# A change to a kernel

A Trainium2 kernel in raw Bass. Each change is traced through the code before it is run; then its result is given, and at the end why.

## The inputs

From the reference program:

~~~python
D_MODEL = 1024
BATCH = 1
SEQ = 1024
DEPTH = 1
RET_HEADS = 4
RET_HEAD_DIM = D_MODEL // 2 // RET_HEADS
RET_WIDTH = RET_HEADS * RET_HEAD_DIM
RET_CHUNK = 128
DN_HEADS = 4
DN_HEAD_DIM = D_MODEL // 2 // DN_HEADS
DN_WIDTH = DN_HEADS * DN_HEAD_DIM
DN_CHUNK = 64
CONV_WIDTH = 4
ROPE_THETA = 10000.0
N_GROUPS = 4
EXPERTS_PER_GROUP = 8
N_EXPERTS = N_GROUPS * EXPERTS_PER_GROUP
TOP_K = 2
D_EXPERT = D_MODEL // 2
N_MOD = 6
NORM_EPS = 1e-6
IN_COLS = 4 * RET_WIDTH + 4 * DN_WIDTH + 2 * DN_HEADS
GRID_W = 64
NA_HEAD_DIM = 64
NA_WIDTH = D_MODEL // 2
NA_HEADS = NA_WIDTH // NA_HEAD_DIM
NA_KH = 8
NA_KW = 16
GLA_HEADS = 4
GLA_VAL_WIDTH = D_MODEL - NA_WIDTH
GLA_DV = GLA_VAL_WIDTH // GLA_HEADS
GLA_DK = GLA_DV // 2
GLA_KEY_WIDTH = GLA_HEADS * GLA_DK
GLA_GATE_RANK = 16
GLA_GATE_NORM = 16.0
GLA_CHUNK = 64
D_MIX = NA_WIDTH + GLA_VAL_WIDTH
D_FF = 4 * D_MODEL
D_IN = sum(IN_SPLITS)
EPS = 1e-6
_drawn_inputs = setup_inputs
def setup_inputs(seed=0):
    out = dict(first_inputs(seed))
    for name, value in second_inputs(seed + 1).items():
        if name != "x":
            out[name + "_2"] = value
    return out
def setup_inputs(seed=0):
    import zlib
    import numpy as np
    out = dict(_drawn_inputs(seed))
    spreads = {}
    factors = {'dn_norm_w': 3.976,
     'norm2_w': 2.831,
     'b_group': 3.707,
     'b_expert': 5.624,
     'final_norm_w': 4.217,
     'ln_mix_g_2': 3.141,
     'na_rpb_2': 143.125,
     'gla_gate_bias_fwd_2': 4.309,
     'gla_gate_bias_bwd_2': 4.503,
     'gla_norm_g_2': 20.675,
     'ln_ff_g_2': 10.845,
     'ln_final_g_2': 21.625}
    for name, (base, spread) in spreads.items():
        noise = np.random.default_rng([zlib.crc32(name.encode()), seed]).standard_normal(out[name].shape)
        drawn = base * np.exp(spread * noise) if base else spread * noise
        out[name] = __import__('jax').numpy.asarray(drawn.astype(out[name].dtype))
    for name, factor in factors.items():
        out[name] = (out[name] * factor).astype(out[name].dtype)
    return out
~~~

## The kernel

This version passes the check below. Parts that the changes do not touch are left out, as marked.

~~~python
import itertools
import math
from collections import namedtuple
from contextlib import ExitStack
import numpy as np
import concourse.bass as bass
from concourse import mybir
F32 = mybir.dt.float32
I32 = mybir.dt.int32
U32 = mybir.dt.uint32
ALU = mybir.AluOpType
ACT = mybir.ActivationFunctionType
AX = mybir.AxisListType
ds = bass.ds
P = 128
T = 1024
D = 1024
NT = T // P
NK = D // P
# ... lines 20 to 25 left out
DC = 64
GROUPS, PER_GROUP = 4, 8
NE = GROUPS * PER_GROUP
DE = D // 2
FULLS = 2 * T // (P // 2 + 1)
BLOCKS = FULLS + NE // 2
ROWS, W = 16, 64
KH, KW = 8, 16
NAH, NAD = 8, 64
DK, DV = 64, 128
DFF = 4 * D
# ... lines 37 to 42 left out
KEPT = 6 * P + 2 + 8 + W
EARLY_AT, TABLES_AT, A_AT, N_AT, U_AT = 3584, 11136, 11904, 11904 + 32 * KB, 11904 + 64 * KB
def shape_constants():
# ... lines 46 to 54 left out
    c["behind"] = same & (j > i[None, :])
# ... lines 56 to 58 left out
    q = i % W
    start = np.clip(q - KW // 2, 0, W - KW)[:, None]
    k = np.arange(W)[None, :]
# ... lines 62 to 78 left out
        m.inc = (sem, step)
# ... lines 80 to 83 left out
    def up(self):
        self.made += 1
        return Mark(self.sem, self.made * self.step, self.step)
# ... lines 87 to 90 left out
class Program:
    def __init__(self, nc, ctx, io):
        self.nc, self.ctx, self.io, self.signals, self.named = nc, ctx, io, {}, {}
# ... lines 94 to 106 left out
    def on(self, names, loads="", gathers="", way=""):
        names, loads, gathers = names.split(), loads.split(), gathers.split()
        made = [self.flag(n + way) for n in names] + [self.flag(n + way, 16) for n in loads] + [self.flag(n + way, 16, new=True) for n in gathers]
        return namedtuple("Signals", names + loads + gathers)(*made)
    def retire(self, signals):
        for signal in signals:
            self.signals.pop(signal.name)
            if not signal.alone:
                self.spare[signal.step].append(signal)
    def area(self, name, shape, dtype=F32):
        self.named[name] = self.named.get(name, 0) + 1
        return self.nc.sbuf_tensor(f"{name}_{self.named[name]}", list(shape), dtype)
# ... lines 119 to 131 stand in the diff
        self.k, self.ctx = k, ExitStack()
    def __enter__(self):
        return self
    def __call__(self, name, *shape, dt=F32):
        return self.ctx.enter_context(self.k.area(name, shape, dt))
    def __exit__(self, *failed):
        self.ctx.close()
def wide(ap, axis, n):
    shape = list(ap.shape)
    shape.insert(axis, n)
    return ap.unsqueeze(axis).broadcast_to(shape)
# ... lines 143 to 164 left out
def transposes(k, bank, src, n=4):
# ... lines 166 to 177 left out
def front_areas(k):
    f = front_at
    return Front(k.at("x_first", f(32), P, NT, D), [k.at(f"xn_first{n}", f(84 + 4 * n), P, D) for n in range(2)], k.at("x_scrap", f(92), P, D), k.at("ss_first", f(96), P, NT),
                 k.at("mod_acc", f(100), P, 6 * D), [k.at(f"wa{n}", f(124 + 8 * n), P, 2 * D) for n in range(RING)], k.at("cT", f(148), P, NK),
# ... lines 182 to 184 left out
def front(k, b, hT, affine, affine_rows, cols, gate2, ret_s, wz):
    s = k.on("acc_zero c_silu ada_step columns_made columns_out affine_ready squared eps_added rstd xn_ready turned_0 turned_1 half_0_out half_1_out projected "
             "rows_out_a rows_out_v angle_ready sine_made rest_made rest_out",
             "c_loaded pos_loaded ada_bias wa_0 wa_1 wa_2 x_got_0 x_got_1 x_got_2 x_got_3 w_0 w_1")
# ... lines 189 to 194 left out
    k.meet()
    k.retire(s)
def front_ada_load(k, s, b, q):
# ... lines 198 to 200 left out
    rows = k.io["w_ada"][q % NK * P:(q % NK + 1) * P, q // NK * 2 * D:(q // NK + 1) * 2 * D]
    k.nc.sync.dma_start(b.ring[n][:, :], rows).then_inc(*(s.wa_0, s.wa_1, s.wa_2)[n].up().inc)
def front_w_load(k, s, b, at):
    cols = k.io["w_in"][:, at * BANK:(at + 1) * BANK].rearrange("(k p) c -> p k c", p=P)
    k.nc.sync.dma_start(b.w[at % 2][:, :, :], cols).then_inc(*(s.w_0, s.w_1)[at % 2].up().inc)
def front_sync(k, s, b):
    sy, io = k.nc.sync, k.io
# ... lines 208 to 213 left out
    for n, got in enumerate((s.x_got_0, s.x_got_1, s.x_got_2, s.x_got_3)):
        rows = io["x"][2 * n * P:2 * (n + 1) * P, :].rearrange("(m p) c -> p m c", p=P)
        sy.dma_start(b.x[:, 2 * n:2 * (n + 1), :], rows).then_inc(*got.up().inc)
# ... lines 217 to 236 left out
def front_ada_vector(k, s, b, q):
# ... lines 238 to 243 left out
    part = b.acc[:, j * 2 * D:(j + 1) * 2 * D]
    v.scalar_tensor_tensor(part, b.ring[n][:, :], b.cT[:, q % NK:q % NK + 1], part, ALU.mult, ALU.add).then_inc(*s.ada_step.up().inc)
def front_vector(k, s, b, hT, affine, affine_rows, cols, gate2):
# ... lines 247 to 263 left out
    for at in range(4):
        for m in range(NT):
# ... lines 266 to 281 left out
            if at == 3 and m == 5:
                v.wait_ge(*s.rest_made(5))
                for n, dst in enumerate((b.gate1[0][:, :], b.gate1[1][:, :], gate2[:, 0:BANK], gate2[:, BANK:])):
                    v.tensor_copy(dst, k.bank[(5, 6, 7, 4)[n]][:, :]).then_inc(*V.up().inc)
# ... lines 286 to 293 left out
        src = k.bank[5 + 2 * (i % 2)][:, (f - 4) * P:(f - 3) * P]
# ... lines 295 to 299 left out
        src = k.bank[4 + 2 * (i % 2)][:, f * P:(f + 1) * P]
# ... lines 301 to 307 left out
def front_scalar(k, s, b, hT, affine):
# ... lines 309 to 314 left out
    for i in range(NT):
# ... lines 316 to 318 left out
        a.activation(b.scrap[:, :], b.x[:, i, :], ACT.Square, scale=D ** -0.5, accum_out=b.ss[:, i:i + 1]).then_inc(*s.squared.up().inc)
# ... lines 320 to 341 left out
def front_columns(k, b, bank, parts):
    for n, j in enumerate(parts):
        for f in range(NK):
            at = j * D + f * P
            t = k.nc.tensor.matmul(bank[:, n * NK + f:n * NK + f + 1], b.acc[:, at:at + P], k.c("ones")[:, 0:1], start=True, stop=True)
    return t
def front_tensor(k, s, b, hT):
# ... lines 349 to 354 left out
    for at in range(4):
        pe.wait_ge(*(s.w_0, s.w_1)[at % 2](at // 2 + 1))
# ... lines 357 to 370 left out
def front_rest(k, s, b, n):
    pe = k.nc.tensor
    if n == 0:
        pe.wait_ge(*s.ada_step(3 * NK))
        front_columns(k, b, k.bank[4], (3, 4))
        for j in range(2 * NK):
            at = (3 + j // NK) * D + j % NK
            t = pe.matmul(k.bank[4][:, 2 * NK + j:2 * NK + j + 1], b.acc[:, at:at + D - j % NK:NK], k.c("ones")[:, 0:1], start=True, stop=True)
# ... lines 379 to 381 left out
    for at, bank in (((2 * D, 5), (2 * D + BANK, 6), (5 * D, 7)), ((5 * D + BANK, 4),))[n]:
        pe.matmul(k.bank[bank][:, :], k.c("ones"), b.acc[:, at:at + BANK], start=True, stop=True).then_inc(*s.rest_made.up().inc)
def rotary_vector(k, s, b):
# ... lines 385 to 396 left out
    v.tensor_tensor(ang, wide(b.posf[:, :], 2, DH // 2), wide(k.c("inv_freq"), 1, NT), ALU.mult).then_inc(*V.up().inc)
# ... lines 398 to 404 left out
        src = ang
# ... lines 406 to 408 left out
            src = red
        v.wait_ge(*V.now())
        v.tensor_scalar(red, red, turn * two_pi, np.pi, ALU.add, ALU.min).then_inc(*V.up().inc)
        v.wait_ge(*V.now())
        v.tensor_scalar(red, red, -np.pi, None, ALU.max).then_inc(*s.angle_ready.up().inc)
Retention = namedtuple("Retention", "qk qkT t1 kw sT o ss state")
# ... lines 415 to 421 stand in the diff
def retention(k, s, f, hT, retT, z, wz, y_rows, rpb_rows, conv_s, conv_b):
    at = lambda name, kb, n: [k.at(f"r_{name}{j}", front_at(kb) + j * n * 4, P, n) for j in range(2)]
    b = Retention(at("qk", 68, 2 * BANK), at("qkT", 76, 2 * BANK), at("t1", 84, 2 * BANK), at("kw", 92, BANK), at("sT", 96, BANK), at("o", 100, BANK),
                  [k.at(f"r_ss{j}", front_at(158.5) + 32 * j, P, RH) for j in range(2)], k.at("r_state", front_at(104), P, BANK))
    zero = k.at("zero", front_at(158), P, P)
    retention_sync(k, s, zero, y_rows, rpb_rows, conv_s, conv_b)
    retention_vector(k, s, b, f)
    retention_gpsimd(k, s, b, f, zero)
# ... lines 430 to 447 stand in the diff
    for m in range(NT):
        if m >= 2:
            pe.wait_ge(*s.z_out(m - 1))
        for f in range(NK):
            t = pe.matmul(k.bank[6 + m % 2][:, :], hT[:, f, m * P:(m + 1) * P], wz[:, f, :], start=f == 0, stop=f == NK - 1)
            if f == NK - 1:
# ... lines 454 to 462 left out
def retention_rows(b, f, n, i):
# ... lines 464 to 466 left out
    return x[:, :, 0, :], x[:, :, 1, :], y, t4, wide(f.cos[:, i, :], 1, 2 * RH), wide(f.sin[:, i, :], 1, 2 * RH)
# ... lines 468 to 470 left out
def retention_vector_tile(k, s, b, f, n):
# ... lines 472 to 474 left out
    for i in range(n, NT, 2):
# ... lines 476 to 487 left out
        v.tensor_tensor(heads(b.kw[n][:, :]), heads(b.qk[n][:, BANK:]), wide(k.c("ret_key"), 2, DH), ALU.mult).then_inc(*s.key_ready.up().inc)
# ... lines 489 to 503 left out
        v.tensor_tensor(heads(b.o[n][:, :]), heads(bank[1][:, :]), wide(k.c("ret_out"), 2, DH), ALU.mult).then_inc(*s.o_taken.up().inc)
# ... lines 505 to 518 left out
def retention_gpsimd(k, s, b, f, zero):
    g = k.nc.gpsimd
    g.memset(zero[:, :], 0.0).then_inc(*s.zeroed.up().inc)
# ... lines 522 to 556 left out
        src = bank[2][:, :].rearrange("p (h t) -> p h t", h=RH)
# ... lines 558 to 598 left out
def channels_load(k, s, wbuf, w, col0, n):
    cols = w[:, col0 + n * P:col0 + (n + 1) * P].rearrange("(k p) c -> p k c", p=P)
    k.nc.sync.dma_start(wbuf[n % 2][:, :, :], cols).then_inc(*(s.w_0, s.w_1)[n % 2].up().inc)
def channels_tensor(k, s, wbuf, xT, n, evacuated):
    pe = k.nc.tensor
    pe.wait_ge(*(s.w_0, s.w_1)[n % 2](n // 2 + 1))
# ... lines 605 to 610 left out
CONV_SIGNALS = ("ab_made ab_out ab_turned ab_taken a_ready neg_rate soft_part g_ready g_sums gcum_ready tail_ready g_exp beta_ready "
# ... lines 612 to 614 left out
def delta_conv_areas(k):
    f = front_at
    return Conv([k.at(f"w_qkv{n}", f(124 + 4 * n), P, NK, P) for n in range(2)], k.at("conv_w", f(132), P, 12, 4),
                [k.at(f"conv_raw{n}", f(48 + 4.25 * n), P, T + 3) for n in range(2)], [k.at(f"conv_out{n}", f(57 + 4 * n), P, T) for n in range(2)],
                k.at("w_ab", f(132.25), P, NK, 2 * RH), k.at("abT", f(65), P, T), [k.at(f"conv_sq{h}", f(69 + 2 * h), P, 4, P) for h in range(2)],
                k.at("conv_ss", f(73), P, 2 * RH, NT), k.at("ab", f(73.25), P, NT, 2 * RH), k.at("alog", f(132.75), P, RH), k.at("dt_bias", f(132.75) + 32, P, RH),
# ... lines 621 to 627 stand in the diff
    channels_load(k, s, b.wbuf, io["w_in"], 4 * BANK, 0)
    sy.dma_start(b.cw[:, :, :], io["conv"]).then_inc(*s.taps_loaded.up().inc)
    sy.dma_start(b.alog[:, :], spread(io["a_log"], RH)).then_inc(*s.a_log_loaded.up().inc)
    sy.dma_start(b.dtb[:, :], spread(io["dt_bias"], RH)).then_inc(*s.dt_loaded.up().inc)
# ... lines 632 to 655 stand in the diff
    for p in range(PAIRS):
        b3 = b.bias[:, p, :].rearrange("p (r c) -> p r c", c=W)
        g.tensor_tensor(b3, b3, wide(k.c("window"), 1, 2 * KH - 1), ALU.add).then_inc(*s.bias_ready.up().inc)
Conv = namedtuple("Conv", "wbuf cw raw conv wab abT sq ss ab alog dtb dnw u0 u1 u2 bias")
def thin_side(h, rows):
    return slice(h * P // 2, h * P // 2 + rows)
def thin_projection(k, w, xT, rows, bank):
    for f in range(NK):
        for h in range(2):
            t = k.nc.tensor.matmul(k.bank[bank + h][thin_side(h, rows), :], w[:, f, :], xT[:, f, h * BANK:(h + 1) * BANK], start=f == 0, stop=f == NK - 1)
    return t
def delta_conv_tensor(k, s, b, hT, d):
    pe = k.nc.tensor
    pe.wait_ge(*s.w_ab_loaded(1))
# ... lines 670 to 689 left out
            for h, out in enumerate((s.half_0_out, s.half_1_out)):
                if j >= 2:
                    pe.wait_ge(*out(j - 1))
                transposes(k, k.bank[4 + 2 * (j % 2) + h], b.conv[j % 2][:, h * BANK:(h + 1) * BANK]).then_inc(*s.channels_turned.up().inc)
def delta_conv_half(k, dtok, j, h):
# ... lines 695 to 703 stand in the diff
        a.activation(b.abT[side, h * BANK:(h + 1) * BANK], k.bank[h][side, :], ACT.Copy).then_inc(*s.ab_out.up().inc)
    a.wait_ge(*s.ab_taken(2))
    a.activation(d.beta[:, :, :], b.ab[:, :, RH:], ACT.Sigmoid).then_inc(*s.beta_ready.up().inc)
    a.wait_ge(*s.a_log_loaded(1))
    a.activation(b.alog[:, :], b.alog[:, :], ACT.Exp).then_inc(*s.neg_rate.up().inc)
    a.wait_ge(*s.a_ready(1))
    u = b.u1[:, :, :]
    a.activation(u, b.u0[:, :, :], ACT.Abs).then_inc(*A.up().inc)
    a.wait_ge(*A.now())
    a.activation(u, u, ACT.Exp, scale=-1.0).then_inc(*A.up().inc)
    a.wait_ge(*A.now())
    a.activation(u, u, ACT.Ln, bias=1.0).then_inc(*s.soft_part.up().inc)
    a.wait_ge(*s.front_zero(2))
    for n in range(13):
        if n:
            j = n - 1
            a.wait_ge(*s.channels_turned(2 * j + 1))
            a.activation(*delta_conv_half(k, dtok, j, 0), ACT.Copy).then_inc(*s.half_0_out.up().inc)
            if j < 2 * RH:
                for h, out in enumerate((s.half_0_out, s.half_1_out)):
                    a.wait_ge(*out(j + 1))
                    if j:
                        a.wait_ge(*s.summed(2 * (j - 1) + h + 1))
                    a.activation(b.sq[h][:, :, :], dtok[:, 4 * h:4 * h + 4, j * P:(j + 1) * P], ACT.Square).then_inc(*s.squared.up().inc)
        if n == 1:
            a.wait_ge(*s.tail_ready(1))
            a.activation(d.etail[:, :, :], b.u2[:, :, :], ACT.Exp).then_inc(*s.g_exp.up().inc)
            a.activation(d.gtot[:, :, :], gate_sums(k, 1), ACT.Exp).then_inc(*s.g_exp.up().inc)
        if n < 12:
            a.wait_ge(*s.projected(n + 1))
            if n >= 2:
                a.wait_ge(*s.taps_made(n - 1))
            for h in range(2):
                raw = b.raw[n % 2][:, 3 + h * BANK:3 + (h + 1) * BANK]
                a.activation(raw, k.bank[2 * (n % 2) + h][:, :], ACT.Copy).then_inc(*s.raw_ready.up().inc)
            a.wait_ge(*s.taps_made(n + 1))
            a.activation(b.conv[n % 2][:, :], b.conv[n % 2][:, :], ACT.Silu).then_inc(*s.conv_ready.up().inc)
def delta_conv_vector(k, s, b, dtok, d):
# ... lines 742 to 749 left out
    v.wait_ge(*s.dt_loaded(1))
    u = b.u0[:, :, :]
    v.tensor_tensor(u, b.ab[:, :, 0:RH], wide(b.dtb[:, :], 1, NT), ALU.add).then_inc(*s.a_ready.up().inc)
# ... lines 753 to 758 left out
    v.scalar_tensor_tensor(d.gl[:, :, :], u, -1.0, wide(b.alog[:, :], 1, NT), ALU.mult, ALU.mult).then_inc(*s.g_ready.up().inc)
    v.wait_ge(*s.taps_loaded(1))
    v.wait_ge(*s.front_zero(2))
    for n in range(13):
        if n:
            j = n - 1
            v.wait_ge(*s.channels_turned(2 * n))
            v.tensor_copy(*delta_conv_half(k, dtok, j, 1)).then_inc(*s.half_1_out.up().inc)
# ... lines 767 to 786 left out
def delta_conv_gpsimd(k, s, b, dtok, z, d):
    g = k.nc.gpsimd
    g.wait_ge(*s.dn_norm_loaded(1))
    for i in range(NT):
        zi = heads(z[:, i, :])
        g.tensor_tensor(zi, zi, wide(b.dnw[:, :], 1, RH), ALU.mult).then_inc(*k.G.up().inc)
    for j in range(12):
        rows = dtok[:, :, j * P:(j + 1) * P]
        if j < 2 * RH:
# ... lines 796 to 804 left out
            g.tensor_tensor(rows, rows, wide(ss, 2, P), ALU.mult).then_inc(*k.G.up().inc)
            if j == 2:
                near_bias_gpsimd(k, s, b)
        else:
# ... lines 809 to 812 left out
            g.tensor_tensor(rows, rows, d.beta[:, :, h:h + 1].broadcast_to([P, NT, P]), ALU.mult).then_inc(*k.G.up().inc)
# ... lines 814 to 820 left out
def delta(k, hT, dtok, z, d, deltaT, res_s, res_b):
# ... lines 822 to 825 left out
    one = k.on("zeroed state_ready")
    s = [k.on(DELTA_SIGNALS, way=f"_{n}") for n in range(STREAMS)]
# ... lines 828 to 830 left out
    interleave(*(delta_vector(k, one, s[n], tiles[n], d, dtok, z, state, n) for n in streams))
    interleave(*(delta_scalar(k, s[n], tiles[n], deltaT, n) for n in streams))
    interleave(*(delta_gpsimd(k, s[n], tiles[n], d, dtok, n) for n in streams))
    interleave(*(delta_tensor(k, one, s[n], tiles[n], dtok, state, n) for n in streams))
    k.meet()
# ... lines 836 to 843 left out
def delta_vector(k, one, s, b, d, dtok, z, state, n):
# ... lines 845 to 848 left out
    for c in range(NT // STREAMS):
# ... lines 850 to 871 left out
        v.tensor_tensor(heads(b.dec), heads(b.B), wide(k.c("level1"), 1, RH), ALU.mult).then_inc(*m.inc)
        v.wait_ge(*m)
        mu = s.U_ready.up()
        v.scalar_tensor_tensor(heads(U), heads(b.dec), -1.0, wide(k.c("ident"), 1, RH), ALU.mult, ALU.add).then_inc(*mu.inc)
# ... lines 876 to 878 left out
        v.scalar_tensor_tensor(heads(X), heads(bank[0][:, :]), -1.0, wide(k.c("ident"), 1, RH), ALU.mult, ALU.add).then_inc(*mx.inc)
# ... lines 880 to 894 left out
        v.tensor_tensor(R, dtok[:, i, 2 * BANK:], bank[1][:, :], ALU.subtract).then_inc(*s.R_ready.up().inc)
# ... lines 896 to 945 left out
        src = bank[0][:, :].rearrange("p (h t) -> p h t", h=RH)
        a.activation(deltaT[:, :, i * P:(i + 1) * P], src, ACT.Copy).then_inc(*s.mix_out.up().inc)
        yield
def delta_gpsimd(k, s, b, d, dtok, n):
# ... lines 950 to 952 left out
    for c in range(NT // STREAMS):
        i = STREAMS * c + n
        krow = dtok[:, i, BANK:2 * BANK]
        if c:
            g.wait_ge(*s.applied(2 * c))
        g.tensor_tensor(heads(b.gb), wide(k.c("until"), 1, RH), wide(d.gl[:, i, :], 2, P), ALU.mult).then_inc(*s.spread.up().inc)
        g.tensor_tensor(heads(b.kb), heads(krow), wide(d.beta[:, i, :], 2, DH), ALU.mult).then_inc(*s.spread.up().inc)
        yield from pause(4)
        g.wait_ge(*s.exps(2 * (c + 1)))
        g.tensor_tensor(heads(b.dec), heads(b.dec), wide(k.c("until"), 1, RH), ALU.mult).then_inc(*s.scaled.up().inc)
# ... lines 963 to 965 left out
        g.tensor_tensor(heads(krow), heads(krow), wide(d.etail[:, i, :], 2, DH), ALU.mult).then_inc(*s.scaled.up().inc)
# ... lines 967 to 971 left out
        g.tensor_tensor(heads(BM[1]), heads(b.B), wide(k.c("level2"), 1, RH), ALU.mult).then_inc(*s.BM_next.up().inc)
        yield from pause(2)
        for level in range(1, TOP + 1):
            yield
            if level < TOP:
                g.wait_ge(*s.BX_made(TOP * c + level))
                g.tensor_tensor(heads(BM[(level + 1) % 2]), heads(b.B), wide(k.c(f"level{LEVELS[level + 1]}"), 1, RH), ALU.mult).then_inc(*s.BM_next.up().inc)
# ... lines 979 to 983 left out
def delta_tensor(k, one, s, b, dtok, state, n):
# ... lines 985 to 988 left out
    for c in range(NT // STREAMS):
        i = STREAMS * c + n
        row = dtok[:, i, :]
# ... lines 992 to 1064 left out
def residual_areas(k, gate1):
    f = front_at
    return Residual([k.at(f"w_mixed{h}", f(16 * h), P, NK, BANK) for h in range(2)], [k.at(f"x_mixed{m}", f(32 + 4 * m), P, D) for m in range(NT)],
                    [k.at(f"xn_mixed{n}", f(64 + 4 * n), P, D) for n in range(2)], [k.at(f"gated{n}", f(72 + 2 * n), P, BANK) for n in range(4)],
                    k.at("ss_mixed", f(80), P, NT), gate1)
def residual_signals(k):
    return k.on("out_made rows_gated x_added squared eps_added rstd xn_ready turned_0 turned_1 half_0_out half_1_out",
                "w_got_0 w_got_1 x_got_0 x_got_1 x_got_2 x_got_3 x_stored xn_stored_0 xn_stored_1", way="_res")
def residual_prefetch(k, s, b, delta_s):
    sy = k.nc.sync
# ... lines 1075 to 1078 left out
def residual(k, s, b, retT, deltaT, hT, affine, x_out, xn_out):
# ... lines 1080 to 1084 left out
    k.meet()
    k.retire(s)
def residual_sync(k, s, b, x_out, xn_out):
    sy = k.nc.sync
# ... lines 1089 to 1150 left out
def residual_scalar(k, s, b, hT, affine):
    a = k.nc.scalar
    for m in range(NT + 1):
        if m < NT:
# ... lines 1155 to 1159 left out
            a.activation(xn, x, ACT.Square, scale=D ** -0.5, accum_out=ss).then_inc(*s.squared.up().inc)
# ... lines 1161 to 1170 left out
def route(k, h2T, gates, where, tokens, experts):
    early, late = packed(k, "route", N_AT), packed(k, "route", N_AT + 144 * KB)
    b = Route(early("w", NK, NL), early("b", NL), early("logits", NT, NL), early("eq", NT, NE), early("gp", NT, 8), early("top", NT, 8), early("ix", NT, 8, dt=U32),
# ... lines 1174 to 1176 left out
              late("w2", NT, NE), late("row_of", NT, 2), late("blk_of", NT, 2), late("parts", 2, NT, 2, dt=U32), late("hp0", P), late("hp1", P), late("hb0", BLOCKS),
              late("hb1", BLOCKS), late("pos", NT, 2), early("lT", T), early("fresh", SAME - 1))
    s = k.on("columns_made columns_out logits_made group_shifted group_exp ratio_ready ratio_exp chosen_ready ranks_made places_ready places_read",
             "w_group_loaded w_expert_loaded b_group_loaded b_expert_loaded")
    sy, io = k.nc.sync, k.io
# ... lines 1182 to 1188 left out
    k.meet(sync=False)
# ... lines 1190 to 1199 left out
def route_tensor(k, s, b, h2T):
# ... lines 1201 to 1214 left out
    for n in range(NT):
        for j in range(2):
            pe.wait_ge(*s.places_ready(2 * n + j + 1))
            t = pe.matmul(k.bank[3][:, 0:BLOCKS], (b.hp0, b.hp1)[j][:, :], (b.hb0, b.hb1)[j][:, :], start=n + j == 0, stop=n + j == NT)
# ... lines 1219 to 1229 left out
def route_vector(k, s, b, gates, where, tokens, experts):
# ... lines 1231 to 1234 left out
        src = lg[:, :, GROUPS + n * PER_GROUP:GROUPS + (n + 1) * PER_GROUP]
# ... lines 1236 to 1253 left out
    v.tensor_tensor(ixf[:, :, 0:2], ixf[:, :, 0:2], wide(a2, 2, 2), ALU.add).then_inc(*V.up().inc)
# ... lines 1255 to 1262 left out
    for j in range(2):
        v.tensor_tensor(b.hot[:, j], wide(k.c("row")[:, 0:NE], 1, NT), ixf[:, :, j:j + 1].broadcast_to([P, NT, NE]), ALU.is_equal).then_inc(*V.up().inc)
# ... lines 1265 to 1273 left out
    for n in range(NT):
        for j in range(2):
# ... lines 1276 to 1279 left out
            v.tensor_scalar((b.hb0, b.hb1)[j][:, :], k.c("row")[:, 0:BLOCKS], b.blk_of[:, n, j:j + 1], k.c("token")[:, n:n + 1],
                            ALU.is_equal, ALU.mult).then_inc(*s.places_ready.up().inc)
    v.wait_ge(*s.places_read(2 * NT))
    v.tensor_copy(tokens[:, 0:BLOCKS], k.bank[3][:, 0:BLOCKS]).then_inc(*V.up().inc)
    v.memset(tokens[:, BLOCKS:], 0).then_inc(*V.up().inc)
    return known
def route_groups_vector(k, s, b):
# ... lines 1287 to 1291 left out
    for h in range(2):
        src = k.bank[6 * h][:, 4 * h * NL:4 * (h + 1) * NL].rearrange("p (m e) -> p m e", e=NL)
        v.tensor_tensor(lg[:, 4 * h:4 * h + 4, :], src, wide(b.br[:, :], 1, 4), ALU.add).then_inc(*V.up().inc)
# ... lines 1295 to 1308 left out
    v.tensor_tensor(b.eq[:, :, 0:GROUPS], wide(k.c("row")[:, 0:GROUPS], 1, NT), ixf[:, :, 0:1].broadcast_to([P, NT, GROUPS]), ALU.is_equal).then_inc(*V.up().inc)
def route_blocks_vector(k, s, b, experts):
    v, V = k.nc.vector, k.V
    rows, row = k.bank[2][:, 0:NE], k.c("row")
    v.wait_ge(*s.ranks_made(1))
    v.tensor_scalar(b.low[:, :], rows, -float(P // 2), None, ALU.add).then_inc(*V.up().inc)
# ... lines 1315 to 1317 left out
    v.tensor_tensor(b.cnt[:, :, :], b.low[:, :].unsqueeze(2).broadcast_to([P, NE, NT]), wide(k.c("steps"), 1, NE), ALU.is_gt).then_inc(*V.up().inc)
# ... lines 1319 to 1322 left out
    v.scalar_tensor_tensor(b.left[:, :], full, -float(P), rows, ALU.mult, ALU.add).then_inc(*V.up().inc)
# ... lines 1324 to 1328 left out
    for n, d in enumerate((1, 2, 4, 8, 16)):
        src, dst = ((b.upto0, b.upto1), (b.upto1, b.upto0))[n % 2]
        v.wait_ge(*V.now())
        v.tensor_tensor(dst[:, :, 16:], src[:, :, 16:], src[:, :, 16 - d:16 - d + NE], ALU.add).then_inc(*V.up().inc)
    total = dst[:, :, 16:]
    v.wait_ge(*V.now())
    v.tensor_tensor(b.first[:, :, :], total, b.first[:, :, :], ALU.subtract).then_inc(*V.up().inc)
    v.tensor_tensor(b.blk[:, 0:FULLS, :], wide(total[:, 0, :], 1, FULLS), row[:, 0:FULLS].unsqueeze(2).broadcast_to([P, FULLS, NE]), ALU.is_le).then_inc(*V.up().inc)
    v.tensor_tensor(b.blk[:, FULLS:, :], wide(total[:, 1, :], 1, NE), row[:, 0:NE].unsqueeze(2).broadcast_to([P, NE, NE]), ALU.is_le).then_inc(*V.up().inc)
# ... lines 1338 to 1355 left out
def route_places_vector(k, s, b, where):
# ... lines 1357 to 1360 left out
    v.tensor_tensor(place, ranks, wide(b.whole[:, :], 1, NT), ALU.is_lt).then_inc(*V.up().inc)
# ... lines 1362 to 1366 left out
    v.tensor_tensor(place, place, wide(in_full, 1, NT), ALU.mult).then_inc(*V.up().inc)
    v.wait_ge(*V.now())
    v.tensor_tensor(place, place, wide(in_half, 1, NT), ALU.add).then_inc(*V.up().inc)
# ... lines 1370 to 1385 left out
Experts = namedtuple("Experts", "w1 w3 w2 rows idx xsT act hid hidT y")
# ... lines 1387 to 1402 left out
def experts_pass(k, scale, shift, tokens, experts, known, xn, ys, indices, begin_next):
    n_at = lambda kb: N_AT + kb * KB
    sets = [[k.at(f"e_w{j}_{n}", n_at(48 * n + 16 * j), P, NK, DE) for j in range(2)] + [k.at(f"e_w2_{n}", n_at(48 * n + 32), P, DE // P, D)] for n in range(SETS)]
    b = Experts(*([w[j] for w in sets] for j in range(3)), [k.at(f"e_rows{n}", A_AT + 4 * n * KB, P, D) for n in range(ROWS_AHEAD)],
                k.at("e_idx", n_at(158), P, BLOCKS + 1, 8, dt=U32),
                [k.at(f"e_xsT{n}", n_at(144 + 4 * n), P, NK, P) for n in range(2)], k.at("e_act", n_at(152), P, DE), k.at("e_hid", n_at(154), P, DE),
                k.at("e_hidT", n_at(156), P, DE), [k.at(f"e_y{n}", A_AT + (24 + 4 * n) * KB, P, D) for n in range(2)])
    s = k.on("idx_ready up_made half_0_turned hid_turned half_1_turned down_made silu_ready hidT_out half_0_out y_out_a hid_ready half_1_out y_out_v",
# ... lines 1411 to 1417 left out
    k.nc.sync.wait_ge(*s.down_made(BLOCKS))
    k.nc.sync.wait_ge(*s.y_out_a(BLOCKS))
    k.nc.sync.wait_ge(*s.y_out_v(BLOCKS))
    begin_next()
    k.meet()
    for signal, step in ((s.half_0_turned, 1), (s.half_1_turned, 1), (s.half_0_out, 4), (s.half_1_out, 4)):
        signal.made = signal.base + step * (BLOCKS + 1)
    return s
def used_blocks(engine, experts):
    at = FULLS + NE
    return [engine.value_load(experts[0:1, at + n:at + n + 1], min_val=0, max_val=(NE, NE, 2 * NE)[n]) for n in range(3)]
def group_used(used, at):
    column, _, pair = UNITS[min(at, BLOCKS - 1)]
# ... lines 1431 to 1437 left out
    sy = k.nc.sync
# ... lines 1439 to 1444 left out
def experts_load_group(k, s, b, experts, used, at):
    sy = k.nc.sync
    if at >= BLOCKS:
        return
    with sy.If(group_used(used, at)):
        for u in range(at, min(at + 2, BLOCKS)):
# ... lines 1451 to 1460 left out
def experts_load(k, s, b, experts, used, u):
    sy, io = k.nc.sync, k.io
    up, gate, down = experts_loaded(s)
# ... lines 1464 to 1468 left out
    which = [sy.value_load(experts[0:1, table:table + 1], min_val=0, max_val=NE - 1) for table in tables]
    for load, e in zip(loads, which):
# ... lines 1471 to 1475 left out
        rows = lambda w: io[w][ds(e, 1)].squeeze(0).rearrange("(p k) f -> p k f", p=P)
        sy.dma_start(b.w1[n][:, :, :], rows("w1"), cond=there, bounds_check="skip_entire_dma").then_inc(*up[n].up().inc)
        sy.dma_start(b.w3[n][:, :, :], rows("w3"), cond=there, bounds_check="skip_entire_dma").then_inc(*gate[n].up().inc)
    for load, e in zip(loads, which):
# ... lines 1480 to 1483 left out
        rows = io["w2"][ds(e, 1)].squeeze(0).rearrange("(k p) f -> p k f", p=P)
        sy.dma_start(b.w2[n][:, :, :], rows, cond=there, bounds_check="skip_entire_dma").then_inc(*down[n].up().inc)
# ... lines 1486 to 1496 left out
def experts_gather(k, s, b, xn, at):
    g, n = k.nc.gpsimd, at % ROWS_AHEAD
    got, column = experts_rows_got(s)[n], UNITS[at][0] if at < BLOCKS else BLOCKS
# ... lines 1500 to 1502 left out
    g.indirect_dma_start(out=b.rows[n][:, :], out_offset=None, in_=xn[:, :],
                         in_offset=bass.IndirectOffsetOnAxis(ap=b.idx[:, column, 0:1], axis=0)).then_inc(*got.up().inc)
def experts_gather_group(k, s, b, xn, used, at):
    g = k.nc.gpsimd
    experts_gather(k, s, b, xn, at)
    if at == BLOCKS - 1:
        experts_gather(k, s, b, xn, BLOCKS)
        experts_gathers_done(k, s, BLOCKS + 1)
# ... lines 1511 to 1519 left out
def experts_turn(k, s, b, at, half):
    out = (s.half_0_turned, s.half_1_turned)[half]
    for q in range(4):
        f = half * 4 + q
        t = k.nc.tensor.transpose(k.bank[half][:, q * P:(q + 1) * P], b.rows[at % ROWS_AHEAD][:, f:f + D - NK + 1:NK], k.c("ident"))
# ... lines 1525 to 1528 left out
def experts_blocks(engine, used, work, skip, rest, at=0):
    if at == BLOCKS:
        return
    end = min(at + 2, BLOCKS)
    with engine.If(group_used(used, at)):
        for u in range(at, end):
            with engine.If(unit_used(used, UNITS[u])):
                work(u)
            with engine.Else():
                skip(u)
        experts_blocks(engine, used, work, skip, rest, end)
    with engine.Else():
        rest(at, BLOCKS - at)
# ... lines 1542 to 1550 left out
    (up, gate, down), got = experts_loaded(s), experts_rows_got(s)
# ... lines 1552 to 1614 left out
def experts_rows_out(k, s, b, n, half, scale, shift):
    for q in range(4):
        f = half * 4 + q
        dst, src = b.xsT[n][:, f, :], k.bank[half][:, q * P:(q + 1) * P]
        if half:
            k.nc.vector.tensor_scalar(dst, src, scale[:, f:f + 1], shift[:, f:f + 1], ALU.mult, ALU.add).then_inc(*s.half_1_out.up().inc)
        else:
            k.nc.scalar.activation(dst, src, ACT.Identity, scale=scale[:, f:f + 1], bias=shift[:, f:f + 1]).then_inc(*s.half_0_out.up().inc)
# ... lines 1623 to 1705 left out
def mix_areas(k, cols, gates, where, gate2):
    u = lambda kb: U_AT + int(kb * KB)
    return Mix([k.at(f"x_tile{n}", u(80 + 4 * n), P, D) for n in range(4)], [[k.at(f"y{n}_{j}", u(48 + 8 * n + 4 * j), P, D) for j in range(2)] for n in range(2)],
               [k.at(f"y_idx{n}", u(131.5) + 32 * n, P, 1, dt=U32) for n in range(2 * NT)],
               [k.at(f"x_normed{n}", u(72 + 4 * n), P, D) for n in range(2)], k.at("x_squares", u(64) + 128, P, 4 * NT), k.at("final_w", u(103), P, D),
# ... lines 1711 to 1713 left out
def mix_signals(k):
    return k.on("x_summed squared_1 rstd_1 x_normed squared_2 rstd_2 xn_ready turned_0 turned_1 half_0_out half_1_out projected r_out qk_out v_out idx_ready eps_added",
# ... lines 1716 to 1721 left out
    queue = k.nc.sync if i < 4 else k.nc.scalar
# ... lines 1723 to 1727 left out
def mix_prefetch(k, s, b, x_dram):
    mix_x_load(k, s, b, x_dram, 0)
    k.nc.sync.dma_start(b.norm_w[:, :], spread(k.io["final_norm_w"], D)).then_inc(*s.norm_got.up().inc)
# ... lines 1731 to 1825 left out
def mix_scalar_rows(k, s, b, x_dram, x_out, i):
# ... lines 1827 to 1834 left out
    a.activation(xn, x, ACT.Square, scale=D ** -0.5, accum_out=b.ss[:, 4 * i:4 * i + 1]).then_inc(*s.squared_1.up().inc)
# ... lines 1836 to 1838 left out
    a.activation(xn, x, ACT.Square, scale=D ** -0.5, accum_out=b.ss[:, 4 * i + 1:4 * i + 2]).then_inc(*s.squared_2.up().inc)
    a.wait_ge(*s.squared_2(i + 1))
    a.wait_ge(*s.rstd_2(i + 1))
    a.activation(xn, x, ACT.Copy, scale=b.ss[:, 4 * i + 1:4 * i + 2]).then_inc(*s.xn_ready.up().inc)
# ... lines 1843 to 1882 left out
def decay_prefetch(k, s, b):
    sy, io = k.nc.sync, k.io
# ... lines 1885 to 1887 left out
    for n, way in enumerate(("fwd", "bwd")):
        for h in range(2):
            sy.dma_start(b.gu[thin_side(h, 2 * RANK), n * KW2:(n + 1) * KW2][n * RANK:(n + 1) * RANK, :], io[f"gate_up_{way}"]).then_inc(*s.gates_got.up().inc)
        sy.dma_start(b.gbias[:, n * KW2:(n + 1) * KW2], spread(io[f"gate_bias_{way}"], KW2)).then_inc(*s.gates_got.up().inc)
# ... lines 1892 to 1931 left out
PAIRS = NAH // 2
# ... lines 1933 to 1973 left out
def near_loads(k, mix_s, d, wv, wqk, near, bias_rows):
    sy, io = k.nc.sync, k.io
# ... lines 1976 to 1985 left out
    sy.dma_start(near.bias[:, :, :], bias_rows).then_inc(*d.bias_got.up().inc)
    for lo, n, src in ((0, NT, near.val_even[W:P, 0:NT, :]), (W, NT - 1, near.val_even[0:W, 1:NT, :])):
        sy.dma_start(near.val_odd[lo:lo + W, 0:n, :], src).then_inc(*d.val_odd_got.up().inc)
# ... lines 1989 to 2007 left out
def near_units_scalar(k, d, near):
    a = k.nc.scalar
    for u in range(NT + 4 * PAIRS):
# ... lines 2011 to 2014 left out
        dst = near.val_even[:, m, :] if m is not None else near.qkT[:, c, h * BANK:(h + 1) * BANK]
        a.activation(dst, k.bank[6 + u % 2][:, :], ACT.Copy).then_inc(*d.unit_out.up().inc)
# ... lines 2017 to 2029 left out
def gla_vector(k, s, other, b, qkvr, oacc, n):
# ... lines 2031 to 2035 left out
    for r in range(NT):
# ... lines 2037 to 2053 left out
        for u in range(2):
            v.wait_ge(*s.scored(2 * r + u + 1))
            v.tensor_tensor(two_heads(b.AT[:, :], u), heads(bank[1 + u][:, 0:2 * P]), wide(k.c(mask), 1, 2), ALU.mult).then_inc(*s.AT_ready.up().inc)
# ... lines 2057 to 2142 left out
def gla_tensor(k, s, b, qkvr, la, n):
# ... lines 2144 to 2149 left out
    for r in range(NT):
# ... lines 2151 to 2181 left out
        for p in range(2):
            cols = slice(p * 2 * DV, (p + 1) * 2 * DV)
            for q in range(2):
                rows = slice(q * DC, (q + 1) * DC)
# ... lines 2186 to 2191 left out
        for j, q in enumerate(gla_halves(n)):
            rows = slice(q * DC, (q + 1) * DC)
# ... lines 2194 to 2211 left out
def neighbourhood(k, d, b):
    k.nc.vector.wait_ge(*d.bias_got(1))
# ... lines 2214 to 2225 left out
def near_scalar(k, s, b, n):
    a, q2, sc, st = k.nc.scalar, b.q2[n], b.sc[n], b.st[n]
    yield from pause(n)
    for u, i, p in near_rows(n):
# ... lines 2230 to 2232 left out
        a.activation(q2[0:W, 0:W], b.qkT[0:W, p, at], ACT.Copy, scale=NAD ** -0.5).then_inc(*k.A.up().inc)
        a.activation(q2[W:P, W:P], b.qkT[W:P, p, at], ACT.Copy, scale=NAD ** -0.5).then_inc(*s.q_ready.up().inc)
# ... lines 2235 to 2239 left out
        a.activation(b.qkT[0:W, p, at], k.bank[n][0:W, 0:W], ACT.Copy).then_inc(*k.A.up().inc)
        a.activation(b.qkT[W:P, p, at], k.bank[n][W:P, W:P], ACT.Copy).then_inc(*s.mix_out.up().inc)
def near_vector(k, s, b, n):
    v, V, sc, st = k.nc.vector, k.V, b.sc[n], b.st[n]
    yield from pause(n)
    for u, i, p in near_rows(n):
# ... lines 2246 to 2251 left out
        v.tensor_tensor(sc[:, :], k.bank[n][:, :], b.bias[:, p, dr * W:(dr + KH) * W], ALU.add).then_inc(*m.inc)
# ... lines 2253 to 2272 left out
def near_tensor(k, s, d, b, n):
    pe, bank = k.nc.tensor, k.bank[n]
    yield from pause(n)
    for u, i, p in near_rows(n):
# ... lines 2277 to 2282 left out
        pe.matmul(bank[:, :], b.q2[n][:, :], b.qkT[:, PAIRS + p, lo * W:(lo + KH) * W], start=True, stop=True).then_inc(*s.scored.up().inc)
# ... lines 2284 to 2305 left out
def out_prefetch(k, s, b):
    for h, got in enumerate((s.w_got_0, s.w_got_1)):
        rows = k.io["w_out_2"][:, h * BANK:(h + 1) * BANK].rearrange("(k p) c -> p k c", p=P)
        k.nc.sync.dma_start(b.w[h][:, :, :], rows).then_inc(*got.up().inc)
# ... lines 2310 to 2312 left out
    sy = k.nc.sync
# ... lines 2314 to 2361 left out
def out_scalar(k, s, b):
    a = k.nc.scalar
    for m in range(NT + 1):
        if m < NT:
# ... lines 2366 to 2369 left out
            a.activation(xn, x, ACT.Square, scale=D ** -0.5, accum_out=ss).then_inc(*s.squared.up().inc)
# ... lines 2371 to 2407 left out
    sy, (q, down) = k.nc.sync, divmod(ph, 2)
# ... lines 2409 to 2415 left out
        src = k.io["w_ff2"][q * D + kh * BANK:q * D + (kh + 1) * BANK, nh * BANK:(nh + 1) * BANK]
    else:
        src = k.io["w_ff1"][kh * BANK:(kh + 1) * BANK, q * D + nh * BANK:q * D + (nh + 1) * BANK]
    got = (s.w_got_0, s.w_got_1, s.w_got_2, s.w_got_3)[role]
    sy.dma_start(mlp_blocks(b, ph)[role][:, :, :], src.rearrange("(k p) c -> p k c", p=P)).then_inc(*got.up().inc)
def mlp(k, s, b, out_s, out_b, out):
    k.nc.sync.dma_start(b.norm_w[:, :], spread(k.io["ln_final_g_2"], D)).then_inc(*s.norm_got.up().inc)
# ... lines 2423 to 2483 left out
def mlp_scalar(k, s, b, x, out):
# ... lines 2485 to 2495 left out
    for at in range(NT):
# ... lines 2497 to 2499 left out
        a.activation(b.sq[:, :], x[at][:, :], ACT.Square, scale=D ** -0.5, accum_out=b.ss[:, at:at + 1]).then_inc(*s.squared.up().inc)
# ... lines 2501 to 2539 left out
def mlp_up_vector(k, s, b, q, step, col, th):
    v, ph = k.nc.vector, 2 * q
    for g in range(4):
        dst, src = b.uT[:, col + g, th * BANK:(th + 1) * BANK], k.bank[4 * ((ph + step) % 2) + g][:, :]
        v.wait_ge(*mlp_made(s, ph, step, g))
        if step == 6:
            v.wait_ge(*s.relu_ready(4 * q + g + 1))
            m = s.added.up()
            v.tensor_tensor(dst, dst, src, ALU.mult).then_inc(*m.inc)
# ... lines 2549 to 2552 left out
        v.tensor_tensor(dst, dst, src, ALU.add).then_inc(*m.inc)
        v.wait_ge(*m)
        v.scalar_tensor_tensor(dst, dst, 0.0, dst, ALU.max, ALU.mult).then_inc(*s.u_ready.up().inc)
def mlp_down_vector(k, s, x, ph, step, rows, cols, g):
    v = k.nc.vector
    dst = x[4 * rows + g][:, cols * BANK:(cols + 1) * BANK]
    v.wait_ge(*mlp_made(s, ph, step, g))
    v.tensor_tensor(dst, dst, k.bank[4 * ((ph + step) % 2) + g][:, :], ALU.add).then_inc(*s.added.up().inc)
# ... lines 2561 to 2577 left out
        for step, rows, cols in ((0, 0, 0), (1, 0, 0), (2, 0, 1), (3, 1, 1), (4, 1, 1), (5, 0, 1), (6, 1, 0)):
# ... lines 2579 to 2598 left out
def build(nc, io, out):
    with ExitStack() as ctx:
# ... lines 2601 to 2608 left out
        dram = lambda name, *shape: nc.dram_tensor(name, list(shape), F32, kind="Internal").ap()
        xn_rows, y_rows = dram("xn_rows", T, D), dram("y_rows", BLOCKS * P, D)
        x_rows = [dram(f"x_rows{n}", T, D) for n in range(2)]
        rpb_rows, bias_rows = dram("rpb_rows", NAH, 2 * KH - 1, W, 2 * W - 1), dram("bias_rows", P, PAIRS, (2 * KH - 1) * W)
# ... lines 2613 to 2622 left out
        dtok, d, res_b = k.at("dtok", front_at(0), P, NT, 3 * BANK), delta_gates(k), residual_areas(k, b.gate1)
        ret_s, wz = retention_signals(k), k.at("w_z", front_at(124), P, NK, BANK)
        front(k, b, hT, affine, affine_rows, cols, gate2, ret_s, wz)
        conv_s = delta_conv_signals(k)
# ... lines 2627 to 2651 left out
def arrays_of(inputs):
# ... lines 2653 to 2655 left out
    io = {n: a[n][0] for n in ("x", "w_ada", "w_in", "w_out", "w_group", "w_expert", "w1", "w3", "w2",
                               "w_in_2", "w_out_2", "w_ff1_2", "w_ff2_2")}
# ... lines 2658 to 2663 left out
    for n, src in (("a_log", "a_log"), ("dt_bias", "dt_bias"), ("dn_norm_w", "dn_norm_w"), ("b_group", "b_group"),
                   ("b_expert", "b_expert"), ("final_norm_w", "final_norm_w"), ("ln_final_g_2", "ln_final_g_2"),
                   ("gla_norm_g", "gla_norm_g_2"), ("gate_bias_fwd", "gla_gate_bias_fwd_2"), ("gate_bias_bwd", "gla_gate_bias_bwd_2")):
        io[n] = vec(src)
    io["gate_up_fwd"], io["gate_up_bwd"] = a["gla_gate_up_fwd_2"][0], a["gla_gate_up_bwd_2"][0]
    rpb = np.zeros((NAH, 2 * KH - 1, 2 * W - 1), np.float32)
# ... lines 2670 to 2678 left out
    io = {n: nc.dram_tensor(f"in_{n}", a.shape, mybir.dt.from_np(a.dtype), kind="ExternalInput").ap() for n, a in arrays.items()}
# ... lines 2680 to 2683 left out
~~~

## The check

Each version is built for the chip and then run in the instruction-level simulator with its race detector on. The run must end, and the outputs must be finite and agree with the reference within bounds. A version can fail by a data race, a semaphore race, a deadlock, NaN or inf, wrong values, a read of memory that it has not written, or a refusal by the build. The simulator fills memory that was never written with NaN and refuses most reads of bytes that still belong to an earlier tile.

## Change 1, to the kernel above

~~~diff
--- before.py
+++ after.py
@@ -119,13 +119,13 @@
     def at(self, name, offset, *shape, dt=F32):
         self.named[name] = self.named.get(name, 0) + 1
         return self.nc.alloc_sbuf_tensor_at(f"{name}_{self.named[name]}", list(shape), dt, offset=MAP_BASE + offset)
-    def meet(self, sync=True):
+    def meet(self, sync=True, behind=False):
         nc = self.nc
         engines = (nc.tensor, nc.vector, nc.scalar, nc.gpsimd) + ((nc.sync,) if sync else ())
         for engine in engines:
             m = self.barrier.up()
             engine.drain().then_inc(*m.inc)
-        for engine in engines:
+        for engine in engines if sync else engines + (nc.sync,) * behind:
             engine.wait_ge(*m)
 class Areas:
     def __init__(self, k):
@@ -415,7 +415,7 @@
 RET = ("turned_even turned_odd key_ready qk_turned qT_out kT_out scored masked_ready inner_made state_ready o_taken o_squared o_summed eps_added o_root o_ready "
        "o_turned mix_out gate_ready zeroed z_made z_out")
 def retention_signals(k):
-    return k.on(RET, "wz_loaded rpb_spread y_cleared", way="_ret")
+    return k.on(RET, "wz_loaded", way="_ret")
 def retention_prefetch(k, front_s, s, wz):
     k.nc.sync.wait_ge(*front_s.ada_step(3 * NK))
     k.nc.sync.dma_start(wz[:, :, :], k.io["w_in"][:, 7 * BANK:8 * BANK].rearrange("(k p) c -> p k c", p=P)).then_inc(*s.wz_loaded.up().inc)
@@ -430,18 +430,16 @@
     two = range(2)
     weave(rounds(*(retention_scalar(k, s, b, f, retT, n) for n in two)), z_units_scalar(k, s, z), 2.0)
     weave(rounds(*(retention_tensor_tile(k, s, b, f.qkvg, n) for n in two)), z_units_tensor(k, s, hT, wz), 2.0)
-    k.meet()
+    k.meet(sync=False, behind=True)
     k.retire(s)
 def retention_sync(k, s, zero, y_rows, rpb_rows, conv_s, conv_b):
     sy = k.nc.sync
-    sy.dma_start(rpb_rows, wide(k.io["rpb"], 2, W)).then_inc(*s.rpb_spread.up().inc)
+    sy.dma_start(rpb_rows, wide(k.io["rpb"], 2, W)).then_inc(*conv_s.rpb_spread.up().inc)
     sy.wait_ge(*s.zeroed(2))
     rows = y_rows.rearrange("(p b) (r c) -> p (b r) c", p=P, c=P)
-    sy.dma_start(rows, wide(zero[:, :], 1, BLOCKS * D // P)).then_inc(*s.y_cleared.up().inc)
+    sy.dma_start(rows, wide(zero[:, :], 1, BLOCKS * D // P)).then_inc(*conv_s.y_cleared.up().inc)
     sy.wait_ge(*s.z_made(NT))
     delta_conv_prefetch(k, conv_s, conv_b)
-    sy.wait_ge(*s.rpb_spread(1))
-    sy.wait_ge(*s.y_cleared(1))
 def z_units_tensor(k, s, hT, wz):
     pe = k.nc.tensor
     pe.wait_ge(*s.wz_loaded(1))
@@ -621,7 +619,7 @@
                 k.at("dn_norm_w", f(133), P, DH), *(k.at(f"gates_u{n}", f(73.5 + 0.125 * n), P, NT, RH) for n in range(3)),
                 k.at("near_bias", f(76), P, PAIRS, (2 * KH - 1) * W))
 def delta_conv_signals(k):
-    return k.on(CONV_SIGNALS, "w_0 w_1 w_ab_loaded taps_loaded a_log_loaded dt_loaded dn_norm_loaded bias_got bias_stored", way="_conv")
+    return k.on(CONV_SIGNALS, "w_0 w_1 w_ab_loaded taps_loaded a_log_loaded dt_loaded dn_norm_loaded bias_got bias_stored rpb_spread y_cleared", way="_conv")
 def delta_conv_prefetch(k, s, b):
     sy, io = k.nc.sync, k.io
     sy.dma_start(b.wab[:, :, :], io["w_in"][:, 8 * BANK:8 * BANK + 2 * RH].rearrange("(k p) c -> p k c", p=P)).then_inc(*s.w_ab_loaded.up().inc)
@@ -632,24 +630,27 @@
     sy.dma_start(b.dnw[:, :], spread(io["dn_norm_w"], DH)).then_inc(*s.dn_norm_loaded.up().inc)
     channels_load(k, s, b.wbuf, io["w_in"], 4 * BANK, 1)
 def delta_conv(k, s, b, hT, dtok, z, d, rpb_rows, bias_rows):
+    k.nc.sync.wait_ge(*s.rpb_spread(1))
+    near_bias_sync(k, s, b, rpb_rows)
     for n in range(2, 12):
         k.nc.sync.wait_ge(*s.projected(n - 1))
         channels_load(k, s, b.wbuf, k.io["w_in"], 4 * BANK, n)
     k.nc.sync.wait_ge(*s.bias_ready(PAIRS))
     k.nc.sync.dma_start(bias_rows, b.bias[:, :, :]).then_inc(*s.bias_stored.up().inc)
     k.nc.sync.wait_ge(*s.bias_stored(1))
+    k.nc.sync.wait_ge(*s.y_cleared(1))
     delta_conv_tensor(k, s, b, hT, d)
-    delta_conv_scalar(k, s, b, dtok, d, rpb_rows)
+    delta_conv_scalar(k, s, b, dtok, d)
     delta_conv_vector(k, s, b, dtok, d)
     delta_conv_gpsimd(k, s, b, dtok, z, d)
     k.meet()
     k.retire(s)
-def near_bias_scalar(k, s, b, rpb_rows):
+def near_bias_sync(k, s, b, rpb_rows):
     RW = 2 * W - 1
     for h in range(NAH):
         src = bass.AP(rpb_rows.tensor, rpb_rows.offset + h * (2 * KH - 1) * W * RW + W - 1, [[RW - 1, W], [W * RW, 2 * KH - 1], [1, W]])
         dst = b.bias[(h % 2) * W:(h % 2 + 1) * W, h // 2, :].rearrange("p (r c) -> p r c", c=W)
-        k.nc.scalar.dma_start(dst, src).then_inc(*s.bias_got.up().inc)
+        k.nc.sync.dma_start(dst, src).then_inc(*s.bias_got.up().inc)
 def near_bias_gpsimd(k, s, b):
     g = k.nc.gpsimd
     g.wait_ge(*s.bias_got(NAH))
@@ -695,9 +696,8 @@
     return dtok[:, 4 * h:4 * h + 4, j * P:(j + 1) * P], k.bank[4 + 2 * (j % 2) + h][:, :].rearrange("p (m d) -> p m d", d=P)
 def gate_sums(k, n):
     return k.bank[7][:, n * 32:n * 32 + 32].rearrange("p (m h) -> p m h", h=RH)
-def delta_conv_scalar(k, s, b, dtok, d, rpb_rows):
+def delta_conv_scalar(k, s, b, dtok, d):
     a, A = k.nc.scalar, k.A
-    near_bias_scalar(k, s, b, rpb_rows)
     for h in range(2):
         side = thin_side(h, 2 * RH)
         a.wait_ge(*s.ab_made(1))
~~~

### Trace

**Step 1. The diff, hunk by hunk.**
- `meet` gains `behind`. With `sync=False, behind=True`, four engines drain and increment `barrier`, and sync only waits on the last mark.
- `retention_signals` drops the two DMA semaphores `rpb_spread` and `y_cleared`.
- `retention` ends in `k.meet(sync=False, behind=True)`.
- `retention_sync` increments `conv_s.rpb_spread` and `conv_s.y_cleared`, and loses its two final waits.
- `delta_conv_signals` gains the two names.
- `delta_conv`: sync waits `rpb_spread(1)`, issues the eight bias loads into `near_bias`, and later waits `y_cleared(1)`.
- `near_bias_scalar` becomes `near_bias_sync`. The scalar call, its argument and its place in `delta_conv_scalar` go.

**Step 2. Python of the new `meet`.** The loop header parses as `engines if sync else (engines + (nc.sync,) * behind)`. With `sync=True` there are five engines as before. With `sync=False` alone, as in `route`, `behind` is False and the tuple times 0 is empty, so four engines wait. With `behind=True` five wait. All three forms build.

**Step 3. Can sync's barrier wait be met too early or by the wrong increments?** Say the count is B after front's meet. Retention's meet makes marks B+1 to B+4, one per engine, and `m` is B+4. The next full meet makes B+5 to B+9. Tensor cannot add its share of that meet until it has passed `wait_ge(B+4)`, and that value needs all four engines' increments. The value B+4 therefore always means those four. Even if sync reached its wait after tensor's later increment, a `ge` wait would still be true then, and its meaning would not have changed. In the next meet sync adds its own increment, so B+9 cannot be reached without it. The barrier holds.

**Step 4. Retired semaphores.** Sync no longer signals at retention's meet, so the other engines may run on while sync is still before `sy.wait_ge(*s.zeroed(2))` or `sy.wait_ge(*s.z_made(NT))`. `k.retire(s)` puts those semaphores in `spare`. Could a new owner increment one before sync's old wait? `conv_s = delta_conv_signals(k)` runs before retention, so delta_conv's semaphores do not come from that retirement. The next printed allocation for all engines is in `delta` (`k.on("zeroed state_ready")`), whose work follows delta_conv's full `k.meet()`, where sync drains after its old waits. Residual signals are passed into `delta` and are used from there. No increment meets the old wait.

**Step 5. Supply of semaphores.** Front's load list has 12 names of step 16, all retired at its end. Conv's list grows from 9 to 11, which fits in 12. Retention's falls from 3 to 1, so the total is unchanged. The names `rpb_spread` and `y_cleared` are in the namedtuple that both writers and waiters use.

**Step 6. `rpb_rows`: written, then read.** The write is `sy.dma_start(rpb_rows, ...)` with +16 on `conv_s.rpb_spread`. The reader is now on the same queue, and the Trainium skill's DMA page says the same queue does not order a dependent DMA; only the full completion count does. `k.nc.sync.wait_ge(*s.rpb_spread(1))` stands directly before `near_bias_sync`. It asks for base+16, and that semaphore has a single DMA, so the whole spread has landed.

**Step 7. The destination `near_bias`.** It starts at f(76) and holds 4 × 15 × 64 × 4 = 15360 bytes, so f(76) to f(91). In retention this range holds `r_qkT` (76 to 84) and `r_t1` (84 to 92), touched by the compute engines. A sync queue without the barrier would overwrite them while in use. Sync waits for B+4 first, and each share of that mark is an increment on a `drain()`, which the skill's PSUM page gives as waiting until the engine is fully idle. That closes it. The eight loads take disjoint halves and pairs: h=0 uses partitions 0 to 63, pair 0; h=1 uses 64 to 127, pair 0; h=7 uses the upper half, pair 3. All 128 partitions × 4 pairs are written.

**Step 8. The reader of the bias.** GpSimd waits `bias_got(NAH)`, base + 128, after j = 2. Eight DMAs of 16 give exactly 128, so only the full sum passes. The later store waits `bias_ready(PAIRS)`. Unchanged.

**Step 9. A cycle on the sync queue?** The order is: prefetch, barrier, rpb wait, eight loads, then n = 2 waits `projected(1)`. Channels 0 and 1 are prefetched, so tensor can project channel 0 without sync. For n = 6 sync waits `projected(5)`; channel 4's load was issued earlier. For n = 11 it waits `projected(10)`, with channel 9 loaded. The rpb DMA depends on nothing later. The four engines reach the barrier without sync, except through the wz load, which was issued before. The prefetch waits `z_made(8)`, which tensor makes before its drain. No cycle.

**Step 10. Prefetch against wz.** `w_qkv` at f(124) to f(132), and the small tiles up to about f(133.5), lie in `w_z` (124 to 140). The kept `z_made(NT)` wait stands before them, and each consumer in delta_conv has its own load wait, for example `w_ab_loaded(1)` and `dt_loaded(1)`. No consumer relied on the lost sync arrival.

**Step 11. The clearing DMA now outlives retention.** It writes 47 × 128 × 1024 × 4 bytes, about 24.6 MB, and keeps reading `zero`, f(158) to f(158.5). Does delta_conv write there? Its printed tiles lie at 48 to 91 and 124 to 133.5; `dtok` takes 0 to 48. None touch 158. Where `d` and `z` lie is in lines left out, so `d.beta`, `d.gl` and `d.etail` cannot be checked against f(158). `y_rows` itself is used by the experts, and `y_cleared(1)` is waited on by sync before delta_conv's full meet, so everything from `delta` on is ordered behind it.

**Step 12. The removed scalar DMAs.** Scalar issued them first and never waited for them itself, so nothing on scalar loses an order. The source pattern `[[126, 64], [8128, 15], [1, 64]]` is the same, in DRAM, fp32 to fp32, and a plain copy is legal from sync.

**Step 13. Weighing.** No printed line shows a fault. The riskiest new access is the bias load from sync into retention's old tiles; it is closed by the `behind` wait together with `rpb_spread(1)`. The residual doubt is the unseen address of the delta gates and `z` against the still-read `zero` tile, which would be a data race. The forecast is a pass.

Verdict before the run: it passes the check (chance of passing: 83 in 100).

### Result

The version passed the check.

## Why change 1 passed

A near version failed with a data race:

~~~text
RaceCondition: Single-core race (core 0)
WRITE(near_bias_1_116) without proper synchronization with prior op READ(r_qkT0_1_1017) which is PE instruction #630, but this WRITE is only synchronized with PE instructions through #620. The current op is SDMA packets on HWDGE queue of SP (qSPDynamicHW) engines 0,1,2,3,4,5,6,7,8,9,10,11,12,13,14,15 (#48 on engine 0).
Prior Instruction I-1754 :  PE Matmult out=[dt.float32@bank1_set:[[512, 128], [1, 128]]] in=[dt.float32@r_state_1_1029_set:[[512, 128], [1, 128]], dt.float32@r_qkT0_1_1017_set:[[1024, 128], [1, 128]]] start_tensor_calc=False stop_tensor_calc=True tile_size=(128, 128) tile_position=(0, 0) 
[cut]
~~~

From that version to this one:

~~~diff
--- before.py
+++ after.py
@@ -120,5 +120,5 @@
         self.named[name] = self.named.get(name, 0) + 1
         return self.nc.alloc_sbuf_tensor_at(f"{name}_{self.named[name]}", list(shape), dt, offset=MAP_BASE + offset)
-    def meet(self, sync=True):
+    def meet(self, sync=True, behind=False):
         nc = self.nc
         engines = (nc.tensor, nc.vector, nc.scalar, nc.gpsimd) + ((nc.sync,) if sync else ())
@@ -126,5 +126,5 @@
             m = self.barrier.up()
             engine.drain().then_inc(*m.inc)
-        for engine in engines:
+        for engine in engines if sync else engines + (nc.sync,) * behind:
             engine.wait_ge(*m)
 class Areas:
@@ -431,5 +431,5 @@
     weave(rounds(*(retention_scalar(k, s, b, f, retT, n) for n in two)), z_units_scalar(k, s, z), 2.0)
     weave(rounds(*(retention_tensor_tile(k, s, b, f.qkvg, n) for n in two)), z_units_tensor(k, s, hT, wz), 2.0)
-    k.meet(sync=False)
+    k.meet(sync=False, behind=True)
     k.retire(s)
 def retention_sync(k, s, zero, y_rows, rpb_rows, conv_s, conv_b):
~~~

The easiest place to break is the first bias load. `near_bias_sync` writes `near_bias`, f(76) to f(91), which overlaps the retention tiles `r_qkT` (76 to 84) and `r_t1` (84 to 92). Nothing on the sync queue itself makes it wait for the engines that use them: `rpb_spread(1)` covers only the DRAM rows, and the earlier `z_made(NT)` covers PE only up to the last z matmul and leaves out whatever tensor issues after it.

`k.meet(sync=False, behind=True)` adds sync to the waiters, so `engine.wait_ge(*m)` holds the bias loads until tensor, vector, scalar and gpsimd have each incremented `barrier` from a `drain()`. The code sets this order. The skill's PSUM page says a drain waits until the engine is fully idle. Sync need not signal, since the others wait for its loads through their own semaphores.

The near version had `k.meet(sync=False)`, which leaves sync out of both loops. Its message names that gap: the write of `near_bias_1_116` on the SP queue against PE #630 reading `r_qkT0_1_1017`, with sync ordered only through PE #620. That #620 comes from the `z_made(NT)` wait is likely; the message does not say so.

On a chip. No chip run of this version is shown, and a pass in the simulator leaves that open.

The trace in hindsight. Step 7 decided it: it names the overlap with `r_qkT` and the barrier wait that closes it, the pair in the near version's message. Step 3 rightly shows that four drained increments make up the mark. Recounted: 15360 bytes, 8 × 16 = 128, 47 blocks and 24.6 MB, source steps 126 and 8128, lists 12, 9 to 11 and 3 to 1. Steps 4 and 5 lean on the left-out `flag` code, and step 11 leaves open where `z` and the gates lie and assumes unseen users of `y_rows`. The pass settles, for the simulator, the doubt about `zero` being read late and the reuse of semaphores.

To carry over. When DMA loads move to a queue that a barrier leaves out, check that this queue still waits for every engine that used the destination's old tiles; a wait on the DMA's source data does not cover that.
